# A change to a kernel

A Trainium2 kernel in Tile. Each change is traced through the code before it is run; then its result is given, and at the end why.

## The inputs

From the reference program:

~~~python
D_MODEL = 1024
BATCH = 1
SEQ = 512
DEPTH = 2
CHUNK = 64
SB_HEADS = 4
SB_HEAD_DIM = 64
SB_BLOCK = 128
GDN_HEADS = 4
GDN_HEAD_DIM = 128
GDN_CONV = 4
SC_WIDTH = 256
SC_CONV = 3
D_FF = 2816
PLE_DIM = 256
LN_EPS = 1e-5
NORM_EPS = 1e-6
ALPHA = (2 * DEPTH) ** 0.25
BETA = (8 * DEPTH) ** -0.25
SB_WIDTH = SB_HEADS * SB_HEAD_DIM
GDN_WIDTH = GDN_HEADS * GDN_HEAD_DIM
MIX_WIDTH = SB_WIDTH + GDN_WIDTH + SC_WIDTH
OFF_SB = 3 * SB_WIDTH
OFF_GDN_QKV = OFF_SB + 3 * GDN_WIDTH
OFF_GDN_Z = OFF_GDN_QKV + GDN_WIDTH
OFF_GDN_A = OFF_GDN_Z + GDN_HEADS
OFF_GDN_B = OFF_GDN_A + GDN_HEADS
IN_COLS = OFF_GDN_B + 3 * SC_WIDTH
kernel_name = 'hybrid_streaming_encoder_block'
_drawn_inputs = setup_inputs
def setup_inputs(seed: int = 0) -> dict:
    key = jax.random.key(seed)
    ks = jax.random.split(key, 16)
    def nrm(k, shape, scale):
        return scale * jax.random.normal(k, shape, jnp.float32)
    dt = jnp.exp(jax.random.uniform(ks[9], (DEPTH, GDN_HEADS), jnp.float32,
                                    math.log(1e-3), math.log(1e-1)))
    return {
        'x': nrm(ks[0], (BATCH, SEQ, D_MODEL), 1.0),
        'p': nrm(ks[1], (DEPTH, BATCH, SEQ, PLE_DIM), 1.0),
        'ln_g': 1.0 + nrm(ks[2], (DEPTH, 4, D_MODEL), 0.02),
        'ln_b': nrm(ks[3], (DEPTH, 4, D_MODEL), 0.02),
        'ffn_w_in': nrm(ks[4], (DEPTH, 2, D_MODEL, 2 * D_FF), D_MODEL ** -0.5),
        'ffn_w_out': nrm(ks[5], (DEPTH, 2, D_FF, D_MODEL), BETA * D_FF ** -0.5),
        'mix_w_in': nrm(ks[6], (DEPTH, D_MODEL, IN_COLS), D_MODEL ** -0.5),
        'gdn_conv_w': nrm(ks[7], (DEPTH, GDN_CONV, 3 * GDN_WIDTH), GDN_CONV ** -0.5),
        'gdn_a_log': jnp.log(jax.random.uniform(ks[8], (DEPTH, GDN_HEADS), jnp.float32, 1.0, 16.0)),
        'gdn_dt_bias': jnp.log(jnp.expm1(dt)),
        'gdn_norm_w': 1.0 + nrm(ks[10], (DEPTH, GDN_HEAD_DIM), 0.02),
        'sc_conv_w': nrm(ks[11], (DEPTH, SC_CONV, SC_WIDTH), SC_CONV ** -0.5),
        'mix_w_out': nrm(ks[12], (DEPTH, MIX_WIDTH, D_MODEL), BETA * MIX_WIDTH ** -0.5),
        'ple_w_proj': nrm(ks[13], (DEPTH, PLE_DIM, D_MODEL), BETA * PLE_DIM ** -0.5),
        'ple_w_gate': nrm(ks[14], (DEPTH, D_MODEL, D_MODEL), D_MODEL ** -0.5),
        'ple_b_gate': nrm(ks[15], (DEPTH, D_MODEL), 0.02),
    }
def setup_inputs(seed=0):
    import zlib
    import numpy as np
    out = dict(_drawn_inputs(seed))
    spreads = {}
    factors = {'gdn_norm_w': 8.0, 'ple_b_gate': 8.0}
    for name, (base, spread) in spreads.items():
        noise = np.random.default_rng([zlib.crc32(name.encode()), seed]).standard_normal(out[name].shape)
        drawn = base * np.exp(spread * noise) if base else spread * noise
        out[name] = __import__('jax').numpy.asarray(drawn.astype(out[name].dtype))
    for name, factor in factors.items():
        out[name] = (out[name] * factor).astype(out[name].dtype)
    return out
~~~

## The kernel

This version passes the check below. Parts that the changes do not touch are left out, as marked.

~~~python
import math
from contextlib import ExitStack
import concourse.bass as bass
import concourse.tile as tile
from concourse import mybir
from concourse.masks import make_identity
from concourse._compat import with_exitstack
F16 = mybir.dt.float16
F32 = mybir.dt.float32
BF16 = mybir.dt.bfloat16
AF = mybir.ActivationFunctionType
ALU = mybir.AluOpType
PSUM = bass.MemoryType.PSUM
NOSYNC = mybir.DependencyInfo(mybir.DependencyClass.NoSync, mybir.DependencyReason.SCHED_ONLY)
P = 128
D = 1024
KD = D // P
S = 512
NT = S // P
# ... lines 20 to 24 left out
NORM_EPS = 1e-6
WS = 256.0
IWS = 1.0 / WS
class Block:
    def __init__(self, ctx, tc, ins, out):
        self.tc, self.nc, self.ins, self.out = tc, tc.nc, ins, out
        nc = self.nc
        pool = lambda name, **k: ctx.enter_context(tc.tile_pool(name=name, **k))
        self.const = pool("const", bufs=1)
        self.act = pool("act", bufs=1)
        self.rawp = pool("rawp", bufs=3)
        self.w2 = pool("w2", bufs=4)
        self.tmp = pool("tmp", bufs=6)
        self.small = pool("small", bufs=4)
        self.dram = pool("dram", bufs=2, space=bass.MemoryType.DRAM)
        self.psa = pool("psa", bufs=2, space=PSUM)
        self.psb = pool("psb", bufs=3, space=PSUM)
        self.psc = pool("psc", bufs=3, space=PSUM)
        self.pending, self.block_sums, self.put = [], [], 0
        self.constants()
    def bank(self, name, shape=(P, 512)):
        return self.psb.tile(list(shape), F32, name=name, tag="psb")
    def bank2(self, name, shape=(P, 512)):
        return self.psc.tile(list(shape), F32, name=name, tag="psc")
    def acc(self, name):
        return self.psa.tile([P, 512], F32, name=name, tag="psa")
    def t2(self, name, shape=(P, 512), dt=F32):
        return self.tmp.tile(list(shape), dt, name=name, tag="t2")
    def constants(self):
        nc, const = self.nc, self.const
        self.ident = const.tile([P, P], F32, name="ident")
        make_identity(nc, self.ident)
        self.mhalf = const.tile([P, 16], F32, name="mhalf")
        nc.gpsimd.memset(self.mhalf, -0.5)
        self.ones = const.tile([P, 1], F32, name="ones")
        nc.gpsimd.memset(self.ones, 1.0)
        def select(t, pattern, op, base, mult, fill=0.0):
            nc.gpsimd.affine_select(
                t, t, pattern=pattern, compare_op=op, fill=fill, base=base, channel_multiplier=mult
            )
        self.uin = const.tile([P, 2, 64], F32, name="uin")
        nc.gpsimd.memset(self.uin, 1.0)
        select(self.uin, [[64, 2], [1, 64]], ALU.is_ge, 0, -1)
        select(self.uin, [[-64, 2], [0, 64]], ALU.is_ge, 0, 1)
        self.lst = const.tile([P, 2, 64], F32, name="lst")
# ... lines 70 to 78 stand in the diff
            nc.gpsimd.memset(self.sel[64 * c : 64 * c + 64, c], 1.0)
        self.m1 = const.tile([P, 64], F32, name="m1")
        nc.vector.tensor_tensor(self.m1, self.uin[:, 0], self.uin[:, 1], op=ALU.add)
        self.upper = const.tile([P, 64], F32, name="upper")
        nc.vector.tensor_scalar(self.upper, self.m1, 1e30, None, op0=ALU.mult)
        self.lower = const.tile([P, 64], F32, name="lower")
        nc.vector.tensor_scalar(self.lower, self.m1, 1e30, -1e30, op0=ALU.mult, op1=ALU.add)
        self.chunk1 = const.tile([P, P], F32, name="chunk1")
        nc.vector.tensor_tensor(
            self.chunk1, self.uin.rearrange("p a b -> p (a b)"),
            self.lst.rearrange("p a b -> p (a b)"), op=ALU.add,
        )
        big = self.t2("masks", (P, 2, 4, 16))
        self.mask16 = const.tile([P, 64], F32, name="mask16")
        self.mask32 = const.tile([P, 64], F32, name="mask32")
        nc.gpsimd.memset(big, 1.0)
        select(big, [[-64, 2], [-16, 4], [0, 16]], ALU.is_ge, -16, 1)
        select(big, [[64, 2], [16, 4], [0, 16]], ALU.is_ge, 31, -1)
        nc.gpsimd.memset(big[:, :, 1::2], 0.0)
        nc.vector.tensor_tensor(
            self.mask16.rearrange("p (a b) -> p a b", b=16), big[:, 0], big[:, 1], op=ALU.add
        )
        big = self.t2("masks", (P, 2, 64))
# ... lines 102 to 105 left out
        nc.vector.tensor_tensor(self.mask32, big[:, 0], big[:, 1], op=ALU.add)
        self.later = const.tile([P, P], BF16, name="later")
        nc.gpsimd.memset(self.later, 0.0)
        select(self.later, [[1, P]], ALU.is_gt, 0, -1, fill=-1e30)
        self.identb = const.tile([P, P], BF16, name="identb")
        nc.vector.tensor_copy(self.identb, self.ident)
        self.ntri = const.tile([P, P], F16, name="ntri")
        nc.gpsimd.memset(self.ntri, -1.0)
        select(self.ntri, [[-1, P]], ALU.is_ge, 0, 1)
        self.nones = const.tile([P, P], F16, name="nones")
        nc.gpsimd.memset(self.nones, -1.0)
    def split(self, w, raw):
        for c in range(2):
            cs = slice(c * 1024, (c + 1) * 1024)
            self.split_part(w[:, 0, cs], w[:, 1, cs], raw[:, cs])
    def split_part(self, hi, lo, raw):
        return (
            self.nc.scalar.activation(hi, raw, AF.Copy, scale=WS),
# ... lines 124 to 127 left out
    def load_cols(self, src, c0, pool=None):
        raw = self.rawp.tile([P, 2048], F32, name="raw", tag="raw")
        self.nc.sync.dma_start(
            raw.rearrange("p (k f) -> p k f", k=KD),
            src[:, c0 : c0 + 256].rearrange("(k p) f -> p k f", p=P),
# ... lines 133 to 136 left out
    def load_rows(self, src, k, pool=None):
        raw = self.rawp.tile([P, 2048], F32, name="raw", tag="raw")
        self.loaded = self.nc.sync.dma_start(
            raw.rearrange("p (k f) -> p k f", k=2),
            src[k * P : (k + 2) * P, :].rearrange("(k p) f -> p k f", p=P),
        )
        w = (pool or self.w2).tile([P, 2, 2048], F16, name="w", tag="w")
        self.split(w, raw)
        return w.rearrange("p h (k f) -> p h k f", k=2)
    def ln_consts(self, i, j, pool, tag=None, after=None, **k):
        gb = pool.tile([P, 2, D], F32, name="ln_gb", tag=tag or "ln_gb", **k)
        g, b = gb[:, 0], gb[:, 1]
        dma = self.nc.sync.dma_start(g, self.ins["ln_g"][i, j : j + 1, :].to_broadcast([P, D]))
        self.nc.sync.dma_start(b, self.ins["ln_b"][i, j : j + 1, :].to_broadcast([P, D]))
# ... lines 151 to 153 left out
    def layer_norm(self, t, y, gb, last=False):
# ... lines 155 to 162 left out
        nc.vector.tensor_scalar(rs[:, 0:1], mv[:, 1:2], LN_EPS / ALPHA**2, None, op0=ALU.add)
        nc.gpsimd.tensor_tensor(rs[:, 1:2], rs[:, 0:1], self.mhalf[:, 0:1], op=ALU.pow)
        halves = [y[:, h * 512 : (h + 1) * 512] for h in range(2)]
        for h, yh in enumerate(halves):
# ... lines 167 to 169 left out
        for h, yh in enumerate(halves):
            nc.vector.scalar_tensor_tensor(
                yh, yh, rs[:, 1:2], b[:, h * 512 : (h + 1) * 512], op0=ALU.mult, op1=ALU.add
# ... lines 173 to 177 left out
        if not last:
            self.pending.append((self.xT, t, y, self.next_sums))
# ... lines 180 to 183 left out
    def to_T(self, xT, t, y, sums):
        nc = self.nc
        banks = []
        for h in range(2):
            ps = self.bank("ps_t", (P, 4, P))
            for k in range(4):
                c = h * 512 + k * P
                nc.tensor.transpose(ps[:, k], y[:, c : c + P], self.ident)
            hi, lo = (xT[:, q, 4 * h : 4 * h + 4, t * P : (t + 1) * P] for q in range(2))
            self.turned = (
                nc.scalar.activation(hi, ps, AF.Copy),
# ... lines 195 to 224 left out
    def ffn(self, i, f, j, last=False):
        nc = self.nc
        w_in, w_out = self.ins["ffn_w_in"][i, f], self.ins["ffn_w_out"][i, f]
        xT, x = self.xT, self.x
        xS = self.act.tile([P, 2, 4, 4, 2 * P], F16, name="xS", tag="xT", bufs=2)
        self.xT = self.act.tile([P, 2, KD, S], F16, name="xT", tag="xT", bufs=2)
        groups = [(0, 4), (4, 10), (10, 16), (16, MF)]
        with ExitStack() as ctx:
            pool = lambda name, bufs: ctx.enter_context(
                self.tc.tile_pool(name=name, bufs=bufs, reuse_waits="tile")
# ... lines 235 to 327 left out
            def step(new, old):
# ... lines 329 to 341 left out
                if new is not None:
                    C = self.acc("pC")[:, : 2 * P].rearrange("p (a c) -> p a c", a=2)
# ... lines 344 to 368 left out
    def load_quad(self, w_in, m):
# ... lines 370 to 385 left out
        def rest():
            for to, a, b in ((6, 0, 4), (4, 4, 5), (2, 0, 4), (3, 1, 2)):
                nc.vector.tensor_tensor(f[:, to], f[:, a], f[:, b], op=ALU.add)
            split(slice(4, 7), slice(2, 4))
        split(slice(0, 2))
        return w, rest
    def out_proj(self, t, aT, wo, n, scale):
        for h in range(2):
# ... lines 394 to 403 left out
            self.nc.vector.scalar_tensor_tensor(xs, po, scale, xs, op0=ALU.mult, op1=ALU.add)
    def ple(self, i, j, last=False):
        nc, ins, x, xT = self.nc, self.ins, self.x, self.xT
        self.xT = self.act.tile([P, 2, KD, S], F16, name="xT", tag="xT", bufs=2)
        with self.tc.tile_pool(name="ple", bufs=1, reuse_waits="tile") as pool, \
                self.tc.tile_pool(name="w1", bufs=5, reuse_waits="tile") as self.w1:
            pr = [self.t2("pr", (P, 2, 256)) for _ in range(2)]
            for h in range(2):
                nc.sync.dma_start(
                    pr[h], ins["p"][i, 0, 256 * h : 256 * h + 256].rearrange("(t p) e -> p t e", p=P)
                )
            wg = [self.load_rows(ins["ple_w_gate"][i], k, self.w1) for k in range(0, KD, 2)]
            wp = self.load_rows(ins["ple_w_proj"][i], 0, self.w1)
            bg = pool.tile([P, D], F32, name="bg")
            self.after(nc.sync.dma_start(bg, ins["ple_b_gate"][i : i + 1, :].to_broadcast([P, D])), self.loaded)
            gb = self.ln_consts(i, j, pool)
            pT = pool.tile([P, 2, 2, S], F16, name="pT")
            for t in range(NT):
                ts = slice(t * P, (t + 1) * P)
                pgs = [self.acc("pgate") for _ in range(2)]
                for h in range(2):
                    hs = slice(h * 512, (h + 1) * 512)
                    for m in range(KD):
                        self.mm3(
                            pgs[h], [xT[:, q, m, ts] for q in range(2)],
                            [wg[m // 2][:, q, m % 2, hs] for q in range(2)], m == 0, m == KD - 1,
                        )
                if t == 0:
                    for c in range(2):
                        ps = self.bank2("ps_p", (P, NT, P))
                        for tt in range(NT):
                            nc.tensor.transpose(
                                ps[:, tt], pr[tt // 2][:, tt % 2, c * P : (c + 1) * P], self.ident
                            )
                        hi = pT[:, 0, c].rearrange("p (t q) -> p t q", t=NT)
                        nc.scalar.activation(hi, ps, AF.Copy)
# ... lines 440 to 444 left out
                for h in range(2):
                    hs = slice(h * 512, (h + 1) * 512)
                    gt = self.t2("gate")
                    nc.vector.scalar_tensor_tensor(
                        gt, pgs[h], IWS, bg[:, hs], op0=ALU.mult, op1=ALU.add
                    )
                    nc.scalar.activation(gt, gt, AF.Sigmoid)
                    pp = self.bank2("pp")
                    for m in range(2):
                        self.mm3(
                            pp, [pT[:, q, m, ts] for q in range(2)],
                            [wp[:, q, m, hs] for q in range(2)], m == 0, m == 1,
# ... lines 457 to 460 left out
                    nc.vector.tensor_tensor(x[:, t, hs], x[:, t, hs], gt, op=ALU.add)
                self.layer_norm(t, x[:, t], gb, last)
    def mix(self, i, j, last=False):
        with self.tc.tile_pool(name="w1", bufs=5, reuse_waits="tile") as self.w1, \
                self.tc.tile_pool(name="mix", bufs=1, reuse_waits="tile") as pool:
            self.mix_body(i, j, last, pool)
    def after(self, later, earlier):
        self.tc.add_manual_dep(later.ins, earlier.ins.name, NOSYNC, reason="engine order")
    def silu(self, out, a, scale=1.0):
        self.silu_end = self.nc.scalar.activation(out, a, AF.Silu, scale=scale)
        self.after(self.silu_end, self.tables_end)
    def proj_T(self, w, xT, c, name):
        ps = self.acc(name)
        for k in range(KD):
            self.mm3(
                ps, [w[:, h, k, c * P : (c + 1) * P] for h in range(2)],
                [xT[:, h, k] for h in range(2)], k == 0, k == KD - 1,
            )
        return ps
    def mix_body(self, i, j, last, pool):
# ... lines 481 to 495 stand in the diff
        nc.sync.dma_start(raw, w_in[:, 512:768].rearrange("(k p) f -> p k f", p=P))
        wvab = self.rawp.tile([P, 2, KD, 264], F16, name="wvab", tag="raw")
        for k in (slice(0, 4), slice(4, 8)):
            self.split_part(wvab[:, 0, k, :256], wvab[:, 1, k, :256], raw[:, k])
        self.split_part(wvab[:, 0, :, 256:], wvab[:, 1, :, 256:], rab)
        ps = self.bank2("ps_rows", (P, 64))
        nc.tensor.transpose(ps[:, :55], rows, self.ident[:55, :55])
# ... lines 503 to 509 stand in the diff
        nc.vector.tensor_scalar(nega, nega, -1.0, None, op0=ALU.mult)
        sbv = pool.tile([P, NT, 256], F32, name="sbv")
        ab = pool.tile([P, NT, 8], F32, name="ab")
        for t in range(NT):
            if t == 3:
                self.flush()
            ts = slice(t * P, (t + 1) * P)
            pv = self.acc("pv")
            for k in range(KD):
                self.mm3(pv[:, :264], [xT[:, h, k, ts] for h in range(2)],
# ... lines 520 to 550 stand in the diff
        gc = pool.tile([P, G16], F32, name="gc")
        nc.vector.tensor_copy(gc, pe[:, 0])
        for a in range(2):
            a8 = slice(8 * a, 8 * a + 8)
            gm, d = self.t2("gm", (P, 8, C)), self.t2("gd", (P, 8, C))
            cols = lambda v, n: v.rearrange("p (a b) -> p a b", b=n).to_broadcast([P, 8, C])
            nc.vector.tensor_tensor(gm, cols(g16[:, a8], 1), cols(self.m1, C), op=ALU.mult)
            pl = self.bank("pl", (P, 8, C))
            nc.tensor.matmul(pl, self.chunk1, gm, start=True, stop=True)
            nc.vector.tensor_tensor(d, pl, cols(gc[:, a8], 1), op=ALU.subtract)
            nc.vector.tensor_tensor(gm, d, cols(self.upper, C), op=ALU.max)
            nc.scalar.activation(E[:, a8], gm, AF.Exp, scale=-1.0)
# ... lines 563 to 575 stand in the diff
            nc.scalar.activation(a, ps, AF.Copy, scale=w(3))
            for tap in (2, 1, 0):
                d = 3 - tap
                nc.vector.scalar_tensor_tensor(
                    a[:, d:], ps[:, : S - d], w(tap), a[:, d:], op0=ALU.mult, op1=ALU.add
                )
            return a
# ... lines 583 to 607 stand in the diff
        nc.vector.reciprocal(rk[:, 0], ssk)
        nc.vector.scalar_tensor_tensor(
# ... lines 610 to 637 stand in the diff
        dm = self.dram.tile([8, 16, 16, 16], F32, name="dm")
        for b in range(8):
            nc.sync.dma_start(
                dm[b].rearrange("g r j -> r g j"),
                M[16 * b : 16 * b + 16, :, 16 * (b % 4) : 16 * (b % 4) + 16],
            )
        mb = self.t2("mb", (P, 16, 16))
        nc.sync.dma_start(mb, dm.rearrange("b g r j -> (b g) r j"))
        X = self.t2("X", (P, 2, 16, 16))
        pr = self.t2("prod", (P, 16, 16))
        nc.gpsimd.memset(X[:, 0], 0.0)
        nc.gpsimd.memset(X[:, 0].rearrange("p i j -> p (i j)")[:, ::17], 1.0)
        for r in range(1, 16):
            nc.vector.tensor_tensor(
                pr[:, :r, :r], mb[:, r : r + 1, :r].to_broadcast([P, r, r]),
                X[:, 0, :r, :r].rearrange("p j c -> p c j"), op=ALU.mult,
            )
            nc.vector.tensor_reduce(
                X[:, 0, r, :r], pr[:, :r, :r], axis=mybir.AxisListType.X, op=ALU.add
            )
        nc.vector.tensor_copy(X[:, 1], X[:, 0].rearrange("p i j -> p j i"))
        dx = self.dram.tile([8, 2, 16, 16, 16], F32, name="dx")
        for u in range(2):
            nc.sync.dma_start(dx[:, u].rearrange("b g r j -> b g (r j)"), X[:, u])
        TU = self.rawp.tile([P, 2, G16, C], F32, name="TU", tag="raw")
# ... lines 663 to 672 left out
        qs = pool.tile([P, H, S], F16, name="qs", tag="m4", bufs=4)
        ks = pool.tile([P, H, S], F16, name="ks", tag="m4", bufs=4)
        kl = self.t2("kl", (P, 2, S), F16)
        rows_of = lambda e: slice(64 * e, 64 * e + 64)
        for hp in range(2):
            ps = self.proj_T(wq, xT, hp, "psb")
            for e in range(2):
                own, other, h = rows_of(e), rows_of(1 - e), 2 * hp + e
                nc.scalar.activation(qs[own, h], ps[own], AF.Copy, scale=0.125 * IWS)
# ... lines 682 to 684 left out
        for hp in range(2):
            ps = self.proj_T(wk, xT, hp, "psb")
            for e in range(2):
                own, other, h = rows_of(e), rows_of(1 - e), 2 * hp + e
                nc.scalar.activation(ks[own, h], ps[own], AF.Copy, scale=IWS)
                nc.vector.tensor_copy(ks[other, h], ks[own, h])
                nc.vector.scalar_tensor_tensor(
                    kl[own, hp], ps[own], IWS, ks[own, h], op0=ALU.mult, op1=ALU.subtract
                )
        mT = self.act.tile([P, 2, KD, S], F16, name="mT", tag="xT", bufs=2)
        hlb = self.w1.tile([P, 4, 2, 512], F16, name="hl", tag="w")
        pav, hls = [None] * 2, [[None] * NT for _ in range(H)]
        for n_u, (h, kts) in enumerate(((0, (2, 3)), (0, (1,)), (1, (2, 3)), (0, (0,)), (1, (1,)), (2, (2, 3)),
                       (1, (0,)), (2, (1,)), (3, (2, 3)), (2, (0,)), (3, (1,)), (3, (0,)))):
            hp, e = divmod(h, 2)
            es = slice(64 * e, 64 * e + 64)
            off = {k: 256 * (k == 3) for k in kts}
            n = 512 if kts == (0,) else 384
            zb = self.bank2("zb")[:, :n]
            zt = {k: zb[:, off[k] : off[k] + S - k * P] for k in kts}
            for k in kts:
                kc = slice(k * P, (k + 1) * P)
                nc.tensor.matmul(
                    zt[k], ks[:, h, kc], qs[:, h, k * P :],
                    start=k == kts[0], stop=False, skip_group_check=True,
                )
                nc.tensor.matmul(
                    zt[k], kl[es, hp, kc], qs[es, h, k * P :], start=False, stop=False,
# ... lines 713 to 718 left out
            l = pool.tile([P, 512], F32, name="sp", tag="cv", bufs=5)[:, :n]
            nc.vector.tensor_scalar(l, zb, 40.0, None, op0=ALU.min)
            self.after(nc.scalar.activation(l, l, AF.Exp), tables)
            nc.scalar.activation(l, l, AF.Ln, bias=1.0)
            nc.vector.tensor_tensor(l, zb, l, op=ALU.max)
            pair = hlb[:, n_u % 4]
            nc.scalar.activation(pair[:, 0, :n], l, AF.Copy)
            nc.vector.tensor_tensor(pair[:, 1, :n], l, pair[:, 0, :n], op=ALU.subtract)
            for k in kts:
                hls[h][k] = pair[:, :, off[k] : off[k] + S - k * P]
# ... lines 729 to 737 left out
            self.tables_end = nc.scalar.activation(at, zb, AF.Exp)
            if e == 0 and kts[0] == 2:
                pav[hp] = self.bank2("pav")
            for k in kts:
                a0 = at[:, off[k] : off[k] + S - k * P]
                nc.tensor.matmul(
                    pav[hp][es, k * P :], sbv[:, k, 64 * h : 64 * h + 64], a0,
                    start=k == 2, stop=k == 0, skip_group_check=True,
                )
            if e == 1 and kts == (0,):
                nc.scalar.activation(mT[:, 0, hp], pav[hp], AF.Copy)
                nc.vector.tensor_tensor(mT[:, 1, hp], pav[hp], mT[:, 0, hp], op=ALU.subtract)
        wh, wc, wb = ahead[2:] + [self.load_cols(w_in, OFF_SC)]
        hb, a = ([self.t2(n) for _ in range(2)] for n in ("hb", "sca"))
        for c in range(2):
            nc.scalar.activation(hb[c], self.proj_T(wh, xT, c, "psh"), AF.Copy, scale=IWS)
        for c in range(2):
            nc.vector.scalar_tensor_tensor(
                hb[c], self.proj_T(wc, xT, c, "psc"), IWS, hb[c], op0=ALU.mult, op1=ALU.mult
            )
            w = lambda tap: cw[:, 48 + 2 * tap + c : 49 + 2 * tap + c]
            nc.vector.tensor_scalar(a[c], hb[c], w(2), None, op0=ALU.mult)
            for tap in (1, 0):
                d = 2 - tap
                nc.vector.scalar_tensor_tensor(
                    a[c][:, d:], hb[c][:, : S - d], w(tap), a[c][:, d:], op0=ALU.mult, op1=ALU.add
                )
        for c in range(2):
            nc.vector.scalar_tensor_tensor(
                a[c], self.proj_T(wb, xT, c, "psbb"), IWS, a[c], op0=ALU.mult, op1=ALU.mult
            )
            nc.scalar.activation(mT[:, 0, 6 + c], a[c], AF.Copy)
            nc.vector.tensor_tensor(mT[:, 1, 6 + c], a[c], mT[:, 0, 6 + c], op=ALU.subtract)
        T, U = ([TU[:, u, 8 * a : 8 * a + 8] for a in range(2)] for u in range(2))
        Ms = pool.tile([P, G16, C], F32, name="Ms", tag="m4", bufs=4)
        nc.gpsimd.tensor_tensor(
            Ms, M, self.mask16.rearrange("p (a b) -> p a b", a=1).to_broadcast([P, G16, C]),
            op=ALU.mult,
        )
        nc.gpsimd.tensor_tensor(
            M, M, self.mask32.rearrange("p (a b) -> p a b", a=1).to_broadcast([P, G16, C]),
            op=ALU.mult,
        )
        def blocks(lhs, rhs, name):
            ps = self.bank(name, (P, 8, C))
            for n in range(8):
                for c in range(2):
                    cs = slice(64 * c, 64 * c + 64)
                    nc.tensor.matmul(
                        ps[cs, n], lhs[cs, n], rhs[cs, n], start=True, stop=True
                    )
            return ps
        Q = pool.tile([P, G16, C], F32, name="Q", tag="m4", bufs=4)
        def levels():
            for step, Mx in enumerate((Ms, M)):
                for a in range(2):
                    a8 = slice(8 * a, 8 * a + 8)
                    nc.scalar.activation(Q[:, a8], blocks(Mx[:, a8], U[a], "pq"), AF.Copy)
                    yield
                    pu = blocks(T[a], Q[:, a8], "pu")
                    if step == 0:
                        pt = blocks(Q[:, a8], T[a], "ptt")
                    nc.vector.tensor_tensor(U[a], U[a], pu, op=ALU.add)
                    if step == 0:
                        nc.vector.tensor_tensor(T[a], T[a], pt, op=ALU.add)
                    yield
                if step == 0:
                    yield
# ... lines 806 to 856 stand in the diff
            w = self.load_cols(w_in, OFF_Z + 256 * hp)
# ... lines 858 to 947 stand in the diff
                    gate(n // 2 - 1)
            gate(NT - 1)
        wo = [self.load_rows(ins["mix_w_out"][i], k, self.w1) for k in range(0, KD, 2)]
        gb = self.ln_consts(i, j, self.w2, tag="w", after=self.loaded)
        self.xT = self.act.tile([P, 2, KD, S], F16, name="xT", tag="xT", bufs=2)
        for t in range(NT):
            self.out_proj(t, lambda q, m: mT[:, q, m], wo, KD, IWS / ALPHA)
            self.flush()
            self.layer_norm(t, x[:, t], gb, last)
    def load_x(self):
        self.xT = self.act.tile([P, 2, KD, S], F16, name="xT", tag="xT", bufs=2)
        self.x = self.act.tile([P, NT, D], F32, name="x_tok")
        self.start = True
        for t in range(NT - 1):
            self.load_tile(self.xT, t)
        self.flush()
    def load_tile(self, xT, t):
        self.nc.sync.dma_start(self.x[:, t], self.ins["x"][0, t * P : (t + 1) * P, :])
        self.pending.append((xT, t, self.x[:, t], True))
    def load_start(self, w_in, xT):
        self.start = False
        raws = [self.rawp.tile([P, KD, 256], F32, name="raw", tag="raw") for _ in range(2)]
        ws = [self.w2.tile([P, 2, KD, 256], F16, name="w", tag="w") for _ in range(2)]
        for c in range(2):
            cs = slice(c * P, (c + 1) * P)
            for raw, w, c0 in zip(raws, ws, (0, DFF)):
# ... lines 974 to 977 left out
                for k in (slice(0, 4), slice(4, 8)):
# ... lines 979 to 981 left out
            if c == 0:
                self.load_tile(xT, NT - 1)
        return ws
@with_exitstack
def encoder_block(ctx: ExitStack, tc: tile.TileContext, ins, out, stages="fmfp", layers=range(DEPTH)):
    k = Block(ctx, tc, ins, out)
    n = [(i, j, s) for i in layers for j, s in enumerate(stages)]
# ... lines 989 to 998 left out
_INS = ["x", "p", "ln_g", "ln_b", "ffn_w_in", "ffn_w_out", "mix_w_in", "gdn_conv_w", "gdn_a_log",
        "gdn_dt_bias", "gdn_norm_w", "sc_conv_w", "mix_w_out", "ple_w_proj", "ple_w_gate", "ple_b_gate"]
# ... lines 1001 to 1015 left out
~~~

## The check

Each version is built for the chip and then run in the instruction-level simulator with its race detector on. The run must end, and the outputs must be finite and agree with the reference within bounds. A version can fail by a data race, a semaphore race, a deadlock, NaN or inf, wrong values, a read of memory that it has not written, or a refusal by the build. The simulator fills memory that was never written with NaN and refuses most reads of bytes that still belong to an earlier tile. Tile gives a tile its slot at its first write; tiles of one tag take their slots in the order in which the code first writes them, while other ready work may be reordered; a deadlock over slots is found when the kernel is built.

## Change 1, to the kernel above

~~~diff
--- before.py
+++ after.py
@@ -70,9 +70,6 @@
         nc.gpsimd.memset(self.lst, 1.0)
         select(self.lst, [[-64, 2], [-1, 64]], ALU.is_gt, 0, 1)
         select(self.lst, [[64, 2], [0, 64]], ALU.is_ge, 63, -1)
-        self.usw = const.tile([P, 2, 64], F32, name="usw")
-        nc.vector.tensor_copy(self.usw[:, 0], self.uin[:, 1])
-        nc.vector.tensor_copy(self.usw[:, 1], self.uin[:, 0])
         self.sel = const.tile([P, 2, P], F32, name="sel")
         nc.gpsimd.memset(self.sel, 0.0)
         for c in range(2):
@@ -481,15 +478,20 @@
         nc, ins, xT, x = self.nc, self.ins, self.xT, self.x
         sm = self.small
         w_in = ins["mix_w_in"][i]
-        H, C, G16 = 4, 64, NT * 4
+        H, C, NC, G16 = 4, 64, 2 * NT, NT * 4
+        halves = [slice(64 * e, 64 * e + 64) for e in range(2)]
+        heads = [(hp, e) for hp in range(2) for e in range(2)]
         OFF_Q, OFF_K, OFF_V, OFF_Z, OFF_AB, OFF_SC = 768, 1280, 1792, 2304, 2816, 2824
         rows = self.t2("rows", (55, P))
         nc.sync.dma_start(rows[0:48], ins["gdn_conv_w"][i].rearrange("t (c p) -> (t c) p", p=P))
         nc.sync.dma_start(rows[48:54], ins["sc_conv_w"][i].rearrange("t (c p) -> (t c) p", p=P))
         nc.sync.dma_start(rows[54:55], ins["gdn_norm_w"][i : i + 1, :])
-        hd = sm.tile([P, 2, H], F32, name="hd", bufs=1)
-        nc.sync.dma_start(hd[:, 0], ins["gdn_a_log"][i : i + 1, :].to_broadcast([P, H]))
-        nc.sync.dma_start(hd[:, 1], ins["gdn_dt_bias"][i : i + 1, :].to_broadcast([P, H]))
+        hd = sm.tile([P, 2, 2], F32, name="hd", bufs=1)
+        for e in range(2):
+            for n, name in enumerate(("gdn_a_log", "gdn_dt_bias")):
+                nc.sync.dma_start(
+                    hd[halves[e], n], ins[name][i : i + 1, e::2].to_broadcast([64, 2])
+                )
         rab = sm.tile([P, KD, 8], F32, name="rab", bufs=1)
         nc.sync.dma_start(rab, w_in[:, OFF_AB : OFF_AB + 8].rearrange("(k p) f -> p k f", p=P))
         raw = self.rawp.tile([P, KD, 256], F32, name="raw", tag="raw")
@@ -503,7 +505,7 @@
         cw = pool.tile([P, 64], F32, name="cw")
         nc.vector.tensor_scalar(cw[:, 0:48], ps[:, 0:48], IWS, None, op0=ALU.mult)
         nc.vector.tensor_copy(cw[:, 48:55], ps[:, 48:55])
-        nega = pool.tile([P, H], F32, name="nega")
+        nega = pool.tile([P, 2], F32, name="nega")
         tables = nc.scalar.preload_act_table_set("natural_log_exp_and_others")
         self.after(tables, self.ffn_end)
         self.after(nc.scalar.activation(nega, hd[:, 0], AF.Exp), tables)
@@ -520,31 +522,37 @@
                          [wvab[:, h, k] for h in range(2)], k == 0, k == KD - 1)
             nc.vector.tensor_scalar(ab[:, t], pv[:, 256:264], IWS, None, op0=ALU.mult)
             nc.scalar.activation(sbv[:, t], pv[:, :256], AF.Copy, scale=IWS)
-        g = pool.tile([P, NT, H], F32, name="g")
-        beta = pool.tile([P, NT, H], F32, name="beta")
-        sp = sm.tile([P, NT, H], F32, name="spa")
+        pab = self.bank("pab", (P, NT, 2, 4))
+        for c in range(2):
+            for e in range(2):
+                nc.tensor.matmul(
+                    pab[halves[e], :, c], self.ident[:, halves[c]], ab[:, :, e::2],
+                    start=True, stop=True,
+                )
+        pab = pab.rearrange("p t c m -> p (t c) m")
+        g = pool.tile([P, NC, 2], F32, name="g")
+        beta = pool.tile([P, NC, 2], F32, name="beta")
+        sp = sm.tile([P, NC, 2], F32, name="spa")
         nc.vector.tensor_tensor(
-            g, ab[:, :, 0:4], hd[:, 1:2].to_broadcast([P, NT, H]), op=ALU.add
+            g, pab[:, :, 0:2], hd[:, 1:2].to_broadcast([P, NC, 2]), op=ALU.add
         )
         nc.scalar.activation(sp, g, AF.Abs)
         nc.scalar.activation(sp, sp, AF.Exp, scale=-1.0)
         nc.scalar.activation(sp, sp, AF.Ln, bias=1.0)
         nc.vector.scalar_tensor_tensor(g, g, 0.0, sp, op0=ALU.max, op1=ALU.add)
         nc.vector.tensor_tensor(
-            g, g, nega.rearrange("p (a h) -> p a h", a=1).to_broadcast([P, NT, H]), op=ALU.mult
-        )
-        nc.scalar.activation(beta, ab[:, :, 4:8], AF.Exp, scale=-1.0)
+            g, g, nega.rearrange("p (a h) -> p a h", a=1).to_broadcast([P, NC, 2]), op=ALU.mult
+        )
+        nc.scalar.activation(beta, pab[:, :, 2:4], AF.Exp, scale=-1.0)
         nc.vector.tensor_scalar(beta, beta, 1.0, None, op0=ALU.add)
         nc.vector.reciprocal(beta, beta)
-        g16 = g.rearrange("p t h -> p (t h)")
-        b16 = beta.rearrange("p t h -> p (t h)")
-        pe = self.bank("pe", (P, 5, G16))
+        g16 = g.rearrange("p n h -> p (n h)")
+        pe = self.bank("pe", (P, 4, G16))
         nc.tensor.matmul(pe[:, 0], self.uin, g16, start=True, stop=True)
-        nc.tensor.matmul(pe[:, 1], self.usw, g16, start=True, stop=True)
-        nc.tensor.matmul(pe[:, 2], self.lst, g16, start=True, stop=True)
-        for c in range(2):
-            nc.tensor.matmul(pe[:, 3 + c], self.sel[:, c], g16, start=True, stop=True)
-        eg = pool.tile([P, 5, G16], F32, name="eg")
+        nc.tensor.matmul(pe[:, 1], self.lst, g16, start=True, stop=True)
+        for e in range(2):
+            nc.tensor.matmul(pe[:, 2 + e], self.sel[:, e], g16, start=True, stop=True)
+        eg = pool.tile([P, 4, G16], F32, name="eg")
         nc.scalar.activation(eg, pe, AF.Exp)
         E = pool.tile([P, G16, C], F32, name="E")
         ET = pool.tile([P, G16, C], F32, name="ET")
@@ -563,13 +571,13 @@
             nc.vector.tensor_tensor(d, d, cols(self.lower, C), op=ALU.min)
             self.tables_end = nc.scalar.activation(ET[:, a8], d, AF.Exp)
         kq2 = [
-            self.w2.tile([P, 2, NT, 4, C], F32, name="kq", tag="w") for _ in range(2)
+            self.w2.tile([P, 2, NC, 2, C], F32, name="kq", tag="w") for _ in range(2)
         ]
         kq = [kq2[h // 2][:, h % 2] for h in range(H)]
-        bv = self.w2.tile([P, NT, H, P], F32, name="bv", tag="w")
-        kdec = self.w2.tile([P, NT, H, P], F32, name="kdec", tag="w")
-        ssk = pool.tile([P, NT, H], F32, name="ssk")
-        rk = pool.tile([P, 4, NT, H], F32, name="rk")
+        bv = self.w2.tile([P, NC, 2, P], F32, name="bv", tag="w")
+        kdec = self.w2.tile([P, NC, 2, P], F32, name="kdec", tag="w")
+        ssk = pool.tile([P, NC, 2], F32, name="ssk")
+        rk = pool.tile([P, 4, NC, 2], F32, name="rk")
         def conv(ps, c):
             a = pool.tile([P, S], F32, name="conv", tag="cv", bufs=5)
             w = lambda tap: cw[:, tap * 12 + c : tap * 12 + c + 1]
@@ -583,25 +591,30 @@
         def bc(cols, n=P):
             m = cols.shape[-1]
             return cols.rearrange("p (m a) -> p m a", a=1).to_broadcast([P, m, n])
+        def turn(src, name):
+            pts = [self.bank(name, (P, 4, P)) for _ in range(2)]
+            for n in range(NC):
+                for e in range(2):
+                    nc.tensor.matmul(
+                        pts[n // 4][halves[e], n % 4], src(e, n), self.ident, start=True, stop=True
+                    )
+            return [(pt, slice(4 * b, 4 * b + 4)) for b, pt in enumerate(pts)]
+        def chunks(v):
+            return v.rearrange("p (n c) -> p n c", c=C)
         for hp in range(2):
             w = self.load_cols(w_in, OFF_K + 256 * hp)
             for e in range(2):
                 h = 2 * hp + e
                 a = conv(self.proj_T(w, xT, e, "pk"), 4 + h)
-                self.silu(a, a)
-                nc.vector.tensor_copy(
-                    kq[h][:, :, 0::3, :], a.rearrange("p (t s c) -> p t s c", t=NT, s=2)
-                )
-                pt = self.bank("pkt", (P, NT, P))
-                for t in range(NT):
-                    nc.tensor.transpose(pt[:, t], a[:, t * P : (t + 1) * P], self.ident)
-                sq = self.t2("sq", (P, NT, P))
+                self.silu(kq[h][:, :, 0], chunks(a))
+            for pt, ns in turn(lambda e, n: kq[2 * hp + e][:, n, 0], "pkt"):
+                sq = self.t2("sq", (P, 4, P))
                 nc.scalar.activation(sq, pt, AF.Square)
                 nc.vector.tensor_reduce(
-                    ssk[:, :, h], sq, axis=mybir.AxisListType.X, op=ALU.add
+                    ssk[:, ns, hp], sq, axis=mybir.AxisListType.X, op=ALU.add
                 )
                 nc.vector.tensor_tensor(
-                    kdec[:, :, h], pt, bc(eg[:, 2].rearrange("p (t h) -> p t h", h=H)[:, :, h]),
+                    kdec[:, ns, hp], pt, bc(eg[:, 1].rearrange("p (n h) -> p n h", h=2)[:, ns, hp]),
                     op=ALU.mult,
                 )
         nc.vector.tensor_scalar(ssk, ssk, NORM_EPS, None, op0=ALU.add)
@@ -610,28 +623,25 @@
             rk[:, 2], rk[:, 0], -1.0, beta, op0=ALU.mult, op1=ALU.mult
         )
         nc.vector.tensor_tensor(
-            rk[:, 3], rk[:, 2], eg[:, 0].rearrange("p (t h) -> p t h", h=H), op=ALU.mult
+            rk[:, 3], rk[:, 2], eg[:, 0].rearrange("p (n h) -> p n h", h=2), op=ALU.mult
         )
         nc.gpsimd.tensor_tensor(
-            rk[:, 1], ssk, self.mhalf.rearrange("p (t h) -> p t h", h=H), op=ALU.pow
+            rk[:, 1], ssk, self.mhalf.rearrange("p (n h) -> p n h", h=2), op=ALU.pow
         )
         nc.gpsimd.tensor_tensor(rk[:, 1], rk[:, 1], beta, op=ALU.mult)
-        cneg = rk[:, 3].rearrange("p t h -> p (t h)")
-        nb2 = rk[:, 2].rearrange("p t h -> p (t h)")
+        cneg = rk[:, 3].rearrange("p n h -> p (n h)")
+        nb2 = rk[:, 2].rearrange("p n h -> p (n h)")
         M = E
         for a in range(2):
             a8 = slice(8 * a, 8 * a + 8)
-            pm = self.bank("pm", (P, 2, H, C))
-            for t in range(2):
-                for h in range(H):
-                    for c in range(2):
-                        ks = kq[h][:, 2 * a + t, 3 * c]
-                        nc.tensor.matmul(
-                            pm[64 * c : 64 * c + 64, t, h], ks, ks, start=True, stop=True
-                        )
+            pm = self.bank("pm", (P, 4, 2, C))
+            for n in range(4):
+                for hp, e in heads:
+                    ks = kq[2 * hp + e][:, 4 * a + n, 0]
+                    nc.tensor.matmul(pm[halves[e], n, hp], ks, ks, start=True, stop=True)
             nc.vector.tensor_tensor(M[:, a8], M[:, a8], bc(nb2[:, a8], C), op=ALU.mult)
             nc.vector.tensor_tensor(
-                M[:, a8], M[:, a8], pm.rearrange("p t h c -> p (t h) c"), op=ALU.mult
+                M[:, a8], M[:, a8], pm.rearrange("p n h c -> p (n h) c"), op=ALU.mult
             )
         ahead = [self.load_cols(w_in, c) for c in (0, 256, OFF_SC + 512, OFF_SC + 256)]
         wq, wk = ahead[:2]
@@ -806,51 +816,41 @@
         level = levels()
         for hp in range(2):
             w = self.load_cols(w_in, OFF_V + 256 * hp)
+            pair = []
             for e in range(2):
-                h = 2 * hp + e
                 next(level, None)
-                a = conv(self.proj_T(w, xT, e, "pvv"), 8 + h)
+                a = conv(self.proj_T(w, xT, e, "pvv"), 8 + 2 * hp + e)
                 self.silu(a, a)
-                pt = self.bank("pvt", (P, NT, P))
-                for t in range(NT):
-                    nc.tensor.transpose(pt[:, t], a[:, t * P : (t + 1) * P], self.ident)
-                nc.vector.tensor_tensor(bv[:, :, h], pt, bc(rk[:, 1, :, h]), op=ALU.mult)
-        ssq = pool.tile([P, NT, H], F32, name="ssq")
+                pair.append(chunks(a))
+            for pt, ns in turn(lambda e, n: pair[e][:, n], "pvt"):
+                nc.vector.tensor_tensor(bv[:, ns, hp], pt, bc(rk[:, 1, ns, hp]), op=ALU.mult)
+        ssq = pool.tile([P, NC, 2], F32, name="ssq")
         for hp in range(2):
             w = self.load_cols(w_in, OFF_Q + 256 * hp)
             for e in range(2):
                 h = 2 * hp + e
                 next(level, None)
                 a = conv(self.proj_T(w, xT, e, "pqq"), h)
-                self.silu(kq[h][:, :, 1:3, :], a.rearrange("p (t s c) -> p t s c", t=NT, s=2))
-                pt = self.bank("pqt", (P, NT, P))
-                for t in range(NT):
-                    nc.tensor.transpose(
-                        pt[:, t], kq[h][:, t, 1:3].rearrange("p s c -> p (s c)"), self.ident
-                    )
-                sq = self.t2("sq", (P, NT, P))
+                self.silu(kq[h][:, :, 1], chunks(a))
+            for pt, ns in turn(lambda e, n: kq[2 * hp + e][:, n, 1], "pqt"):
+                sq = self.t2("sq", (P, 4, P))
                 nc.scalar.activation(sq, pt, AF.Square)
-                nc.vector.tensor_reduce(ssq[:, :, h], sq, axis=mybir.AxisListType.X, op=ALU.add)
-        qeps = pool.tile([P, NT, H], F32, name="qeps")
-        for c in range(2):
-            nc.vector.tensor_scalar(
-                qeps[64 - 64 * c : 128 - 64 * c], ssq[64 * c : 64 * c + 64], NORM_EPS,
-                P * NORM_EPS, op0=ALU.add, op1=ALU.mult,
-            )
+                nc.vector.tensor_reduce(
+                    ssq[:, ns, hp], sq, axis=mybir.AxisListType.X, op=ALU.add
+                )
+        qeps = pool.tile([P, NC, 2], F32, name="qeps")
+        nc.vector.tensor_scalar(qeps, ssq, NORM_EPS, P * NORM_EPS, op0=ALU.add, op1=ALU.mult)
         list(level)
         QK = ET
         for a in range(2):
             a8 = slice(8 * a, 8 * a + 8)
-            pm = self.bank("pqk", (P, 2, H, C))
-            for t in range(2):
-                for h in range(H):
-                    for c in range(2):
-                        nc.tensor.matmul(
-                            pm[64 * c : 64 * c + 64, t, h], kq[h][:, 2 * a + t, 3 * c],
-                            kq[h][:, 2 * a + t, 1 + c], start=True, stop=True,
-                        )
+            pm = self.bank("pqk", (P, 4, 2, C))
+            for n in range(4):
+                for hp, e in heads:
+                    k, q = (kq[2 * hp + e][:, 4 * a + n, s] for s in range(2))
+                    nc.tensor.matmul(pm[halves[e], n, hp], k, q, start=True, stop=True)
             nc.vector.tensor_tensor(
-                QK[:, a8], QK[:, a8], pm.rearrange("p t h c -> p (t h) c"), op=ALU.mult
+                QK[:, a8], QK[:, a8], pm.rearrange("p n h c -> p (n h) c"), op=ALU.mult
             )
         zT = self.w1.tile([P, H, S], F32, name="zT", tag="w")
         for hp in range(2):
@@ -858,90 +858,102 @@
             for e in range(2):
                 self.silu(zT[:, 2 * hp + e], self.proj_T(w, xT, e, "pz"), scale=IWS)
         St, outs = None, {}
-        def chunk(t, c):
+        def chunk(n):
             nonlocal St
+            t, c = divmod(n, 2)
             if c == 0:
-                outs[t] = pool.tile([P, H, P], F32, name="o", tag="cv", bufs=5)
-            o = outs[t]
-            hs, os_ = slice(64 * c, 64 * c + 64), slice(64 - 64 * c, 128 - 64 * c)
-            first, final = t == 0 and c == 0, t == NT - 1 and c == 1
+                outs[t] = pool.tile([P, 2, 2, P], F32, name="o", tag="cv", bufs=5)
+            o = outs[t][:, c]
+            first, final = n == 0, n == NC - 1
+            col = lambda v, hp: v[:, 2 * n + hp : 2 * n + hp + 1]
             if first:
-                r2 = bv[:, t]
+                r2 = bv[:, n]
             else:
-                pks = self.bank("pks", (P, H, P))
-                r2 = pool.tile([P, H, P], F32, name="r2", tag="cv", bufs=5)
-                for h in range(H):
+                pks = self.bank2("pks", (P, 2, 2, P))
+                r2 = pool.tile([P, 2, P], F32, name="r2", tag="cv", bufs=5)
+                for s in range(2):
+                    for hp, e in heads:
+                        h = 2 * hp + e
+                        nc.tensor.matmul(
+                            pks[halves[e], s, hp], kq[h][:, n, s], St[:, h], start=True, stop=True
+                        )
+                for hp in range(2):
+                    nc.vector.scalar_tensor_tensor(
+                        r2[:, hp], pks[:, 0, hp], col(cneg, hp), bv[:, n, hp],
+                        op0=ALU.mult, op1=ALU.add,
+                    )
+            pvo = self.bank("pvo", (P, 2, 2, P))
+            vn = pool.tile([P, 2, P], F32, name="vn", tag="cv", bufs=5)
+            for hp, e in heads:
+                es = halves[e]
+                nc.tensor.matmul(
+                    pvo[es, 0, hp], U[n // 4][es, 2 * (n % 4) + hp], r2[es, hp],
+                    start=True, stop=True,
+                )
+            nc.scalar.activation(vn, pvo[:, 0], AF.Copy)
+            if not final:
+                pst = [bank("pst", (P, 2, P)) for bank in (self.bank, self.bank2)]
+                Sn = pool.tile([P, H, P], F32, name="St", tag="St", bufs=2)
+                for hp, e in heads:
+                    es = halves[e]
                     nc.tensor.matmul(
-                        pks[:, h], kq[h][:, t, 2 * c : 2 * c + 2], St[:, h], start=True, stop=True
-                    )
-                for h in range(H):
-                    nc.vector.scalar_tensor_tensor(
-                        r2[hs, h], pks[hs, h], cneg[hs, 4 * t + h : 4 * t + h + 1],
-                        bv[hs, t, h], op0=ALU.mult, op1=ALU.add,
-                    )
-            pvo = self.bank("pvo", (P, H, P))
-            vn = pool.tile([P, H, P], F32, name="vn", tag="cv", bufs=5)
-            for h in range(H):
-                nc.tensor.matmul(
-                    pvo[hs, h], U[t // 2][hs, 4 * (t % 2) + h], r2[hs, h], start=True, stop=True
-                )
-            nc.scalar.activation(vn[hs], pvo[hs], AF.Copy)
-            if not final:
-                pst = self.bank("pst", (P, H, P))
-                Sn = pool.tile([P, H, P], F32, name="St", tag="St", bufs=2)
-                for h in range(H):
-                    nc.tensor.matmul(pst[:, h], kdec[hs, t, h], vn[hs, h], start=True, stop=True)
+                        pst[e][:, hp], kdec[es, n, hp], vn[es, hp], start=True, stop=True
+                    )
                 if first:
-                    nc.vector.tensor_copy(Sn, pst)
+                    for e in range(2):
+                        nc.vector.tensor_copy(
+                            Sn.rearrange("p (h e) d -> p e h d", e=2)[:, e], pst[e]
+                        )
                 else:
-                    for h in range(H):
+                    for hp, e in heads:
+                        h = 2 * hp + e
                         nc.vector.scalar_tensor_tensor(
-                            Sn[:, h], St[:, h], eg[:, 3 + c, 4 * t + h : 4 * t + h + 1],
-                            pst[:, h], op0=ALU.mult, op1=ALU.add,
+                            Sn[:, h], St[:, h], col(eg[:, 2 + e], hp), pst[e][:, hp],
+                            op0=ALU.mult, op1=ALU.add,
                         )
                 St = Sn
-            for h in range(H):
+            for hp, e in heads:
+                es = halves[e]
                 nc.tensor.matmul(
-                    pvo[os_, h], QK[hs, 4 * t + h], vn[hs, h], start=True, stop=True
+                    pvo[es, 1, hp], QK[es, 2 * n + hp], vn[es, hp], start=True, stop=True
                 )
             if first:
-                nc.vector.tensor_copy(o[os_], pvo[os_])
+                nc.vector.tensor_copy(o, pvo[:, 1])
             else:
-                for h in range(H):
+                for hp in range(2):
                     nc.scalar.activation(
-                        o[os_, h], pks[os_, h], AF.Copy,
-                        scale=eg[os_, 1, 4 * t + h : 4 * t + h + 1],
-                    )
-                nc.vector.tensor_tensor(o[os_], o[os_], pvo[os_], op=ALU.add)
+                        o[:, hp], pks[:, 1, hp], AF.Copy, scale=col(eg[:, 0], hp)
+                    )
+                nc.vector.tensor_tensor(o, o, pvo[:, 1], op=ALU.add)
         squares = {}
         def norm(t):
-            o = outs[t]
+            o = outs[t].rearrange("p c h d -> p (c h) d")
             sq = squares[t] = pool.tile([P, H, P], F32, name="sqo", tag="cv", bufs=5)
             nc.scalar.activation(sq, o, AF.Square)
             ss = sm.tile([P, 2, H], F32, name="sso")
             nc.vector.tensor_reduce(ss[:, 0], sq, axis=mybir.AxisListType.X, op=ALU.add)
             nc.vector.scalar_tensor_tensor(
-                ss[:, 0], ss[:, 0], 1.0 / P, qeps[:, t], op0=ALU.mult, op1=ALU.add
+                ss[:, 0], ss[:, 0], 1.0 / P,
+                qeps[:, 2 * t : 2 * t + 2].rearrange("p c h -> p (c h)"), op0=ALU.mult, op1=ALU.add
             )
             nc.gpsimd.tensor_tensor(ss[:, 1], ss[:, 0], self.mhalf[:, :H], op=ALU.pow)
             nc.vector.tensor_tensor(o, o, bc(ss[:, 1]), op=ALU.mult)
         def gate(t):
             o, sq = outs[t], squares[t]
-            pt = self.bank("pot", (P, H, 2, C))
-            for h in range(H):
-                nc.tensor.transpose(pt[:, h], o[:, h], self.ident)
-            om = sq.rearrange("p h (c k) -> p h c k", c=2)
+            pt = self.bank("pot", (P, 2, 2, 2, C))
             for c in range(2):
-                nc.vector.scalar_tensor_tensor(
-                    om[:, :, c], pt[:, :, 1 - c], cw[:, 54:55],
-                    zT[:, :, t * P + 64 * c : t * P + 64 * c + 64], op0=ALU.mult, op1=ALU.mult,
-                )
+                for hp in range(2):
+                    nc.tensor.transpose(pt[:, hp, :, c], o[:, c, hp], self.ident)
+            nc.vector.scalar_tensor_tensor(
+                sq, pt.rearrange("p h e c k -> p (h e) (c k)"), cw[:, 54:55],
+                zT[:, :, t * P : (t + 1) * P], op0=ALU.mult, op1=ALU.mult,
+            )
             hi, lo = (mT[:, q, 2:6, t * P : (t + 1) * P] for q in range(2))
             nc.scalar.activation(hi, sq, AF.Copy)
             nc.vector.tensor_tensor(lo, sq, hi, op=ALU.subtract)
         with self.tc.high_priority(offset=2000):
             for n in range(2 * NT):
-                chunk(n // 2, n % 2)
+                chunk(n)
                 if n % 2:
                     norm(n // 2)
                 elif n:
~~~

### Trace

1. Hunks in order.
- `usw` removed, with its two copies.
- `NC`=8, `halves`, `heads` added. `hd` becomes [P,2,2], loaded per half from `ins[name][i:i+1, e::2]`.
- `nega` becomes [P,2].
- New bank `pab` (psb); `g`, `beta`, `sp` become [P,8,2]; `pe`, `eg` drop from 5 rows to 4; `b16` removed.
- `kq`, `bv`, `kdec`, `ssk`, `rk` reshaped at equal size.
- New `turn` (two psb banks, matmul against `ident`); k path rewritten.
- `rk`, `pm` re-indexed.
- v and q paths use `turn`; `qeps` unswapped; `pqk` re-indexed.
- `chunk(n)`: `pks` moves to psc; `pst` becomes one psb and one psc bank; `norm`, `gate` re-indexed.

2. New layout. Partition = 64e + token in chunk; column = 2n + hp; head h = 2hp + e. The masks `uin`, `lst`, `chunk1`, `m1` are block-diagonal over 64-partition halves, so they serve heads as they served chunks. `usw` was read only by the removed `pe[:, 1]` matmul in the printed code. `b16` has no printed reader.

3. `hd` load. Source `ins[name][i : i + 1, e::2].to_broadcast([64, 2])`: a [1,2] row with element step 2, heads e and e+2, that is hp=0,1. The values match the layout. The innermost dimension is not contiguous. The Trainium skill, "DMA: Bandwidth & Descriptors", says a strided last dimension lowers to one descriptor per element and advises rearranging; it calls this slow, not illegal. The count is 64×2=128 four-byte descriptors per DMA, far under 65,535. Every printed DMA of the passing kernel has a contiguous last dimension, so this is a new kind of operand. Whether the builder accepts it without an explicit permission is not shown in the printed lines; the suspicion stays open.

4. `pab`. `ident[:, halves[c]]` is [128,64] stationary, `ab[:, :, e::2]` is [128,4,4] moving, columns e, e+2, 4+e, 6+e: a of heads e, e+2, then b of the same heads. Output `pab[halves[e], :, c]` is [64,4,4], with out[j] = ab[64c+j]. After the rearrange n = 2t+c, `0:2` is a and `2:4` is b. Four single matmuls with `start=True` clear bits only, and all four (c,e) regions get written. All have K=128, one row tile. DVE reads `pab` for `g` and ACT reads it for `beta`; Tile serializes same-bank pairs of two engines within a tile. Slots: `pab`, `pe`, `pl` in three psb slots, with `pab` released after `beta`.

5. `eg` rows: 0 cumulative, 1 `lst`, 2+e the half sum broadcast by `sel[:, e]`. `gc` copies `pe[:, 0]`, unchanged. `kdec` reads `eg[:, 1]`, the `lst` row. The state update reads `col(eg[:, 2 + e], hp)`, column 2n+hp of half e on all 128 partitions: head h's chunk decay. The output scale `col(eg[:, 0], hp)` now needs no swap. All four agree.

6. `turn`. `src(e, n)` is [128 dims, 64 tokens] stationary with `ident` moving, so the output is [64 tokens,128] at partitions 0 or 64. Each bank is 4×128 fp32 = 2 KiB. n=0..3 fill bank 0 and n=4..7 fill bank 1, both halves. Two of three psb slots are live; their readers need only `eg`, `rk` and a t2 slot. In the v loop `next(level)` runs before `turn`. At a yield `pq` has its copy issued and `pu`, `ptt` have their adds issued, so no generator bank waits on later code. `pair` holds two of five `cv` slots.

7. `kq` writes. `kq[h][:, :, 0]` is written by the k silu, `[:, :, 1]` by the q silu, before `pqk` and `pks` read them. The size per tile is 2×8×2×64×4 = 8 KiB, as before. `ssk[:, ns, hp]` is covered over both `ns` and both hp.

8. `pm`, `pqk`. Group index (n hp) within a: 8a+2n'+hp = 2n+hp, matching `E`, `ET`, `nb2`. `U[n // 4][es, 2 * (n % 4) + hp]`: n=7, hp=1 gives `U[1]` index 7, group 15. The inversion through `dm` and `dx` is indifferent to what a half means.

9. Row tiles in `chunk`. The skill, "PSUM — Partial Sum Buffer", says two TensorE writes from different row tiles of one tiling mode into one bank × quadrant collide. `pvo[es, 0, hp]` and `pvo[es, 1, hp]`: row tile e writes partitions of half e, so different row tiles land in different quadrants, and one quadrant sees one row tile. The state matmuls write all 128 partitions from `kdec[es, n, hp]`; `pst = [bank("pst", ...) for bank in (self.bank, self.bank2)]` gives each e its own tile, which closes that case. `pks` is K=128 throughout.

10. `St` order. `pks[.., s=1, ..]` uses the old state, issued before `St = Sn`. The first chunk writes `Sn` viewed "(h e)", index 2hp+e, both e: all four heads. `St` has two slots; Sn(n) waits on the readers of St(n−2), all in chunk n−1.

11. PSUM slots per chunk. psc: `pks`, `pst[1]`; psb: `pvo`, `pst[0]`, plus `pot` after even n. Each pool has three slots, and every earlier tile's readers are issued before the next chunk. `pav` tiles were released at the `mT` writes.

12. `cv` slots (five). First-write order at n=0: `vn0`, `o0`. n=1: `r2`, `vn1`, then `sq0`: five tiles, with `vn0`, `r2`, `vn1` freed within their chunks. n=2: `o0`, `sq0` live until `gate(0)`, plus `r2`, `vn`, `o1`: five. n=3: `o1`, `r2`, `vn`, `sq1`. The peak is five, so no cycle forms. n=7 skips `pst`.

13. `norm` and `gate`. `o` viewed (c hp) matches `qeps[:, 2t:2t+2]` viewed (c h). `o[:, c, hp]` is [128 = (e, token), 128 dims]; transposed, its columns are (e, token), written to `pt[:, hp, :, c]`, shape [P,2,64] with e step 128. It is an fp32 transpose; the pairing hazard concerns 1- and 2-byte elements. Four transposes fill all 512 columns. The view "(h e) (c k)" gives head 2hp+e and token 64c+k, matching `zT`. The strided transpose output is a second new operand form; the Trainium skill does not say how the builder treats it.

14. Weighing. The indices, slots and row-tile rules trace clean, and no race, deadlock or unwritten read follows from the printed lines. The riskiest new access within the code is the 128-partition state matmul from two row tiles, closed by the `pst` line with two banks. The element-strided `hd` DMA remains the open risk and would surface as a build refusal, but the printed lines show no refusal. The forecast is a narrow pass.

Verdict before the run: it passes the check (chance of passing: 50 in 100).

### Result

The version passed the check.

## Why change 1 passed

A near version failed with a data race:

~~~text
PsumBankConflict: PSUM bank conflict (core 0): PE WRITE(pst_5319) and the earlier PE WRITE(pst_5319) both use PSUM bank 4, partitions 0-31, and nothing orders them: the earlier instruction is PE instruction #6690 and engine PE is only synchronized with PE instructions through #6680. PSUM collision: two Tensor Engine matmuls from different row tiles (stationary operands at SBUF partitions 0 and 64, tiling mode 64x128) write the same PSUM bank quadrant (partitions 0-127 and 0-127) without ordering. The PE array runs different row tiles of one tiling mode concurrently; on trn2 this is NRT error 1004 (PSUM_COLLISION) at 4 or more fp32 columns per matmul and silently wrong sums at 1-2 columns.
[cut]
~~~

From that version to this one:

~~~diff
--- before.py
+++ after.py
@@ -870,5 +870,5 @@
                 r2 = bv[:, n]
             else:
-                pks = self.bank("pks", (P, 2, 2, P))
+                pks = self.bank2("pks", (P, 2, 2, P))
                 r2 = pool.tile([P, 2, P], F32, name="r2", tag="cv", bufs=5)
                 for s in range(2):
@@ -893,18 +893,21 @@
             nc.scalar.activation(vn, pvo[:, 0], AF.Copy)
             if not final:
-                pst = self.bank("pst", (P, H, P))
+                pst = [bank("pst", (P, 2, P)) for bank in (self.bank, self.bank2)]
                 Sn = pool.tile([P, H, P], F32, name="St", tag="St", bufs=2)
                 for hp, e in heads:
                     es = halves[e]
                     nc.tensor.matmul(
-                        pst[:, 2 * hp + e], kdec[es, n, hp], vn[es, hp], start=True, stop=True
+                        pst[e][:, hp], kdec[es, n, hp], vn[es, hp], start=True, stop=True
                     )
                 if first:
-                    nc.vector.tensor_copy(Sn, pst)
+                    for e in range(2):
+                        nc.vector.tensor_copy(
+                            Sn.rearrange("p (h e) d -> p e h d", e=2)[:, e], pst[e]
+                        )
                 else:
                     for hp, e in heads:
                         h = 2 * hp + e
                         nc.vector.scalar_tensor_tensor(
-                            Sn[:, h], St[:, h], col(eg[:, 2 + e], hp), pst[:, h],
+                            Sn[:, h], St[:, h], col(eg[:, 2 + e], hp), pst[e][:, hp],
                             op0=ALU.mult, op1=ALU.add,
                         )
~~~

The weak place is the state update in `chunk`. The change puts heads on partition halves, so the loop over `heads` alternates e = 0, 1, 0, 1. The stationary `kdec[es, n, hp]` is 64×128 and starts at partition 0 or 64, and each output covers all 128 partitions.

The rule, from the message and the Trainium skill, "PSUM — Partial Sum Buffer": unordered matmuls from different row tiles of one tiling mode must not write one bank and quadrant.

The near version wrote `pst[:, 2 * hp + e]` into one tile. Its message reports two writes to `pst_5319` in bank 4, from stationaries at partitions 0 and 64, likely consecutive trips of that loop. Separate columns did not help. The line `pst = [bank("pst", (P, 2, P)) for bank in (self.bank, self.bank2)]` with `pst[e][:, hp]` gives each row tile its own bank.

The original single `pst` was safe because all four matmuls used `kdec[hs, t, h]`, one row tile per chunk.

`pvo[es, 0, hp]` still mixes row tiles in one bank, on different quadrants. The simulator accepts this. The same skill page also quotes a vendor rule that bars different row tiles from one bank at once, with no quadrant exception. The chip case is not run.

The trace in hindsight. Step 9 decided it: the two-bank `pst` line.

Step 6 is false in "need only `eg`, `rk` and a t2 slot". Those readers also make the first writes of `kdec` and `bv`, which take `w` slots in `w2`.

Step 11 is false in "`pot` after even n". `gate` runs after n = 2, 4, 6 and after n = 7, not after n = 0.

The result settles two doubts for the build and simulator: the strided `hd` DMA (steps 3, 14) and the strided transpose output (step 13).

Step 8's claim on the inversion, and step 11's release of `pav`, rested partly on left-out lines.

To carry over. When a change makes neighbouring matmuls take 64-row stationaries from partitions 0 and 64, list the bank and output partitions of each one. Where both cover the same quadrant, check that each row tile has its own PSUM tile, since separate columns of one bank do not keep them apart.
